# A change to a kernel

A Trainium2 kernel in raw Bass for eight cores. Each change is traced through the code before it is run; then its result is given, and at the end why.

## The inputs

From the reference program:

~~~python
D_MODEL = 1024
BATCH = 4
SEQ = 4096
DEPTH = 1
GRID_W = 64
HEAD_DIM = 64
D_ATTN = D_MODEL // 2
N_Q_HEADS = D_ATTN // HEAD_DIM
N_KV_HEADS = 2
Q_PER_KV = N_Q_HEADS // N_KV_HEADS
D_KV = N_KV_HEADS * HEAD_DIM
Q_BLOCK = 128
ROPE_THETA = 10000.0
AXIS_DIM = HEAD_DIM // 2
N_FREQ = AXIS_DIM // 2
D_LRU = D_MODEL // 2
LRU_BLOCKS = 8
LRU_BLOCK_W = D_LRU // LRU_BLOCKS
LRU_C = 8.0
CONV_W = 4
CONV_PAD = (2, 1)
N_DIR = 2
D_MIX = D_ATTN + D_LRU
D_IN = D_ATTN + 2 * D_KV + 2 * D_LRU
D_FF = 4 * D_MODEL
D_PLE = 256
NORM_EPS = 1e-6
def setup_inputs(seed: int = 0) -> dict:
    key = jax.random.key(seed)
    ks = jax.random.split(key, 24)
    f32 = jnp.float32
    nrm = lambda k, shape, s: jax.random.normal(k, shape, f32) * s
    gain = lambda k, shape: 1.0 + 0.02 * jax.random.normal(k, shape, f32)
    u = jax.random.uniform(ks[12], (DEPTH, N_DIR, D_LRU), f32, 0.9, 0.999)
    a0 = u ** (1.0 / LRU_C)
    lam = jnp.log(a0) - jnp.log1p(-a0)
    return {
        "x": nrm(ks[0], (BATCH, SEQ, D_MODEL), 1.0),
        "p": nrm(ks[1], (DEPTH, BATCH, SEQ, D_PLE), 1.0),
        "mix_norm": gain(ks[2], (DEPTH, D_MODEL)),
        "w_in": nrm(ks[3], (DEPTH, D_MODEL, D_IN), D_MODEL ** -0.5),
        "q_norm": gain(ks[4], (DEPTH, HEAD_DIM)),
        "k_norm": gain(ks[5], (DEPTH, HEAD_DIM)),
        "conv_w": nrm(ks[6], (DEPTH, CONV_W, D_LRU), CONV_W ** -0.5),
        "conv_b": nrm(ks[7], (DEPTH, D_LRU), 0.01),
        "lru_wa": nrm(ks[8], (DEPTH, N_DIR, LRU_BLOCKS, LRU_BLOCK_W, LRU_BLOCK_W), LRU_BLOCK_W ** -0.5),
        "lru_ba": nrm(ks[9], (DEPTH, N_DIR, D_LRU), 0.01),
        "lru_wx": nrm(ks[10], (DEPTH, N_DIR, LRU_BLOCKS, LRU_BLOCK_W, LRU_BLOCK_W), LRU_BLOCK_W ** -0.5),
        "lru_bx": nrm(ks[11], (DEPTH, N_DIR, D_LRU), 0.01),
        "lru_lambda": lam,
        "attn_out_norm": gain(ks[13], (DEPTH, D_ATTN)),
        "lru_out_norm": gain(ks[14], (DEPTH, D_LRU)),
        "w_out": nrm(ks[15], (DEPTH, D_MIX, D_MODEL), D_MIX ** -0.5),
        "mlp_norm": gain(ks[16], (DEPTH, D_MODEL)),
        "w_up": nrm(ks[17], (DEPTH, D_MODEL, D_FF), D_MODEL ** -0.5),
        "w_down": nrm(ks[18], (DEPTH, D_FF, D_MODEL), D_FF ** -0.5),
        "ple_norm": gain(ks[19], (DEPTH, D_MODEL)),
        "w_ple_gate": nrm(ks[20], (DEPTH, D_MODEL, D_MODEL), D_MODEL ** -0.5),
        "w_ple_proj": nrm(ks[21], (DEPTH, D_PLE, D_MODEL), D_PLE ** -0.5),
        "final_norm": gain(ks[22], (D_MODEL,)),
    }
~~~

## The kernel

This version passes the check below. Parts that the changes do not touch are left out, as marked.

~~~python
import numpy as np
import concourse.bass as bass
import concourse.mybir as mybir
from concourse.bass_utils import run_bass_kernel_spmd
F32 = mybir.dt.float32
BF16 = mybir.dt.bfloat16
ALU = mybir.AluOpType
AF = mybir.ActivationFunctionType
AX = mybir.AxisListType
D = 1024
S_FULL = 4096
TOK = 2048
D_IN = 1792
D_FF = 4096
EPS = 1e-6
# ... lines 16 to 18 left out
P_MIX, P_MLP, P_PLE, P_CONV, P_CONVB, P_LBA, P_LBX, P_LAM, P_AG, P_LG, P_FG = 0, 8, 16, 24, 44, 48, 56, 64, 72, 76, 80
M_NB, M_TMP, M_THI, M_TLO, M_HBA, M_HBX, M_HCL = 16, 17, 24, 44, 64, 72, 80
# ... lines 21 to 25 left out
    def v(self, off, dims, p0=0, np_=128):
        return bass.AP(self.ap.tensor, self.ap.offset + p0 * self.pstep + off,
                       [[self.pstep, np_]] + [list(d) for d in dims])
    def c(self, lo, hi, p0=0, np_=128):
        return self.v(lo, [[1, hi - lo]], p0, np_)
    def full(self):
        return self.c(0, self.ncols)
    def rev(self, off, n):
        return self.v(off + n - 1, [[-1, n]])
class Place:
    def __init__(self, nc, at, end):
        self.nc, self.at, self.end = nc, at, end
    def take(self, name, ncols, dt):
        t = T(self.nc, name, ncols, dt, self.at)
        self.at += (ncols * (4 if dt == F32 else 2) + 63) // 64 * 64
        assert self.at <= self.end, (name, self.at, self.end)
        return t
class Count:
    def __init__(self, sem):
        self.sem, self.n = sem, 0
    def on(self, inst):
        inst.then_inc(self.sem, 1)
        self.n += 1
        return self.n
# ... lines 50 to 63 left out
def tail_units(tb):
# ... lines 65 to 72 left out
    us += [("proj", tb, 7), ("gap", 2.5), ("hssq", tb, 2)]
    return us
COST = {"lssq": 2.0, "assq": 0.86, "out": 1.72, "hssq": 1.72, "up": 1.72, "down": 1.72, "pgate": 1.72, "proj": 0.43}
def added(tb, k):
# ... lines 77 to 83 stand in the diff
WINDOWS = [([("lssq", tb_) for tb_ in range(4)], 20, 52), (tail_units(0), 67, 131), (tail_units(1), 131, 195), (THIRD[:CUT], 195, 256)]
SLOTS = [[] for _ in range(PAIRS)]
for us_, lo_, hi_ in WINDOWS:
    costs_ = [u_[1] if u_[0] == "gap" else 0.22 if u_[0] == "hssq" and added(*u_[1:]) else COST[u_[0]] for u_ in us_]
    tot_, sum_ = sum(costs_), 0.0
    for u_, c_ in zip(us_, costs_):
# ... lines 90 to 95 stand in the diff
LAST = (REST[:4] + FOURTH[:1] + REST[4:N_DOWN] + FOURTH[1:5] + REST[N_DOWN:-1] + FOURTH[5:9] + REST[-1:] + FOURTH[9:])
BESIDE = {u_ for s_ in SLOTS for u_ in s_}
UNITS = [u_ for s_ in SLOTS for u_ in s_] + LAST
# ... lines 99 to 106 stand in the diff
        EMPTIED.append((e_, 1 + sum(1 for x_, _ in EMPTIED if x_ == e_)))
        if i_ < len(UNITS) - len(LAST):
            BANK.append(6 + k_ % 2)
        else:
            BANK.append((6, 7, 0, 1, 2, 3)[k_ % 6])
        USE_BEFORE.append(max([j_ for j_ in range(k_) if BANK[j_] == BANK[k_]] + [-1]))
# ... lines 113 to 120 left out
for u_ in UNITS:
    if piece_of(u_) is not None:
        if piece_of(u_) not in PIECES:
# ... lines 124 to 127 left out
def build_program():
    nc = bass.Bass("TRN2", target_bir_lowering=False)
    def din(name, shape):
        return nc.dram_tensor(name, list(shape), F32, kind="ExternalInput").ap()
# ... lines 132 to 134 left out
    ropeC = din("ropeC", [S_FULL, 64])
    ropeS = din("ropeS", [S_FULL, 64])
    gqk = din("gqk", [1, 256])
    prm_d = din("prm", [128, 96])
    wbd_d = din("wbd", [16 * 128, 128])
# ... lines 140 to 145 stand in the diff
    out_v = out_d.rearrange("(c p) n -> p c n", p=128)
    END = 229344
    K = Place(nc, 16512, END)
    identf = K.take("identf", 128, F32)
    identb = K.take("identb", 128, BF16)
    ones = K.take("ones", 128, BF16)
    onef = K.take("onef", 16, F32)
    prm = K.take("prm", 96, F32)
# ... lines 154 to 159 stand in the diff
    WP = K.take("WP", 2048, BF16)
    g0 = K.at
    GX = [K.take(f"GX{i}", TOK, BF16) for i in range(4)]
    pt_at = K.at
# ... lines 164 to 171 left out
    A = Place(nc, r0, END)
    XR = [A.take(f"XR{i}", 4100, BF16) for i in range(4)]
    c0 = A.at
    xT = [None, None, A.take("xT2", 8 * 512, BF16)]
    A.at += 6144
    sqx = A.take("sqx", 8 * 512, BF16)
    xT[0] = A.take("xT0", 8 * 512, BF16)
    xT[1] = A.take("xT1", 8 * 512, BF16)
    winq = A.take("winq", 8 * 768, BF16)
# ... lines 181 to 189 left out
    sstb = [A.take(f"sst{k}", 32, F32) for k in range(2)]
    colS = [A.take(f"colS{k}", 4, F32) for k in range(2)]
    colE = [A.take(f"colE{k}", 4, F32) for k in range(2)]
# ... lines 193 to 202 left out
    C = Place(nc, c0, END)
# ... lines 204 to 208 left out
    for i in range(N_SET):
        at_ = B if i < 2 else C
        if i == 2:
            set_at = C.at
# ... lines 213 to 216 left out
    HF = [C.take(f"HF{i}", 1024, F32) for i in range(2)]
    HB = C.take("HB", 2048, F32)
# ... lines 219 to 224 stand in the diff
    ring = [G.take(f"ring{i}", 4096, BF16) for i in range(N_RING)]
    H = [G.take(f"H{i}", 8 * 512, F32) for i in range(2)]
# ... lines 227 to 242 left out
    def PS(bank, off, dims, p0=0, np_=128):
        st = psf.ap[0][0]
        return bass.AP(psf.tensor, psf.offset + p0 * st + bank * 512 + off, [[st, np_]] + [list(d) for d in dims])
    def PSB(bank, off, dims, p0=0, np_=128):
        st = psb.ap[0][0]
        return bass.AP(psb.tensor, psb.offset + p0 * st + bank * 1024 + off, [[st, np_]] + [list(d) for d in dims])
    def PB(s):
        return PS(PAIR_OF[STEP[s]], 0, [[1, 1024]])
    def FB(u):
        return PS(BANK[USE[u]], 0, [[1, 512]])
    def sem(name):
        return nc.alloc_semaphore(name)
# ... lines 255 to 257 left out
    d_x0, d_xT, d_tab = [sem(f"d_x0{i}") for i in range(2)], [sem(f"d_xT{i}") for i in range(3)], [sem(f"d_tab{i}") for i in range(2)]
    s_const, s_pads, s_lam, s_msc, s_winq, s_winf, s_wing = (sem("s_const"), sem("s_pads"), sem("s_lam"), sem("s_msc"),
                                                             sem("s_winq"), sem("s_winf"), sem("s_wing"))
    q_act, q_dve, q_pool = sem("q_act"), sem("q_dve"), sem("q_pool")
    s_sqx, s_sqp, s_ssq, s_l, s_s, s_cpe, s_col = sem("s_sqx"), sem("s_sqp"), sem("s_ssq"), sem("s_l"), sem("s_s"), sem("s_cpe"), sem("s_col")
    s_tab, s_qkv, s_sq, s_vx, s_ss, s_srt, s_qn, s_qr = (sem("s_tab"), sem("s_qkv"), sem("s_sq"), sem("s_vx"),
                                                         sem("s_ss"), sem("s_srt"), sem("s_qn"), sem("s_qr"))
    s_cp, s_qt, s_qke, s_fm, s_fme = sem("s_cp"), sem("s_qt"), sem("s_qke"), sem("s_fm"), sem("s_fme")
    s_qk, s_exp, s_pv, s_ud, s_ua, s_y0, s_ysq = (sem("s_qk"), sem("s_exp"), sem("s_pv"), sem("s_ud"), sem("s_ua"),
                                                  sem("s_y0"), sem("s_ysq"))
    s_fp, s_fa, s_fd = sem("s_fp"), sem("s_fa"), sem("s_fd")
    s_dg, s_gelu, s_xcb, s_aa, s_mul, s_sqt, s_scan, s_yl, s_ylq, s_rl, s_yln = (
# ... lines 270 to 275 stand in the diff
    s_r, s_yan, s_hb, s_at, s_h2, s_gz, s_h3, s_o = (sem("s_r"), sem("s_yan"), sem("s_hb"), sem("s_at"), sem("s_h2"),
                                                    sem("s_gz"), sem("s_h3"), sem("s_o"))
# ... lines 278 to 283 stand in the diff
        @block.sync
        def _(e):
            def tabs(blk):
                sl, gl = blk % 2, blk * 512
                if blk >= 2:
                    e.wait_ge(s_tab, blk - 1)
                e.dma_start(out=tabC[sl].v(0, [[64, 4], [1, 64]]),
                            in_=ropeC[gl:gl + 512, :].rearrange("(t p) f -> p t f", p=128)).then_inc(d_tab[sl], 16)
                e.dma_start(out=tabS[sl].v(0, [[64, 4], [1, 64]]),
                            in_=ropeS[gl:gl + 512, :].rearrange("(t p) f -> p t f", p=128)).then_inc(d_tab[sl], 16)
            e.dma_start(out=prm.full(), in_=prm_d[:, :]).then_inc(d_prm, 16)
            e.dma_start(out=gq.full(), in_=gqk.partition_broadcast(128)).then_inc(d_prm, 16)
# ... lines 296 to 302 left out
            for c in range(8):
# ... lines 304 to 309 stand in the diff
                e.dma_start(out=H[tb % 2].v(0, [[512, 8], [1, 512]]),
                            in_=xT_v[:, :, tb * 512:(tb + 1) * 512]).then_inc(d_hx[tb % 2], 16)
            def stores(tb):
# ... lines 313 to 322 stand in the diff
                    e.wait_ge(d_cv[i], 16)
                if n >= N_RING:
                    e.wait_ge(s_fp, LAST_USE[PIECES[n - N_RING]] + 1)
# ... lines 326 to 331 stand in the diff
                e.wait_ge(s_o, 24 + k + 1)
# ... lines 333 to 337 left out
        def _(e):
            q = Count(q_pool)
            def x_load(blk):
                e.dma_start(out=xT[blk % 3].v(0, [[512, 8], [1, 512]]),
                            in_=xT_v[:, :, blk * 512:(blk + 1) * 512]).then_inc(d_xT[blk % 3], 16)
            def square(out, in_):
                return e.tensor_tensor(out=out, in0=in_, in1=in_, op=ALU.mult)
# ... lines 345 to 360 left out
            def squares(blk):
                e.wait_ge(d_xT[blk % 3], 16 * ((blk - 1) // 3 + 1))
                e.wait_ge(s_ssq, blk)
                for c in range(4, 8):
                    i_ = square(sqx.c(c * 512, (c + 1) * 512), xT[blk % 3].c(c * 512, (c + 1) * 512))
# ... lines 366 to 372 stand in the diff
                if t >= 2:
                    e.wait_ge(s_qr, t - 1)
# ... lines 375 to 383 left out
                e.wait_ge(q.sem, q.n)
                if o:
                    e.tensor_tensor(out=qr.v(0, [[32, 2], [64, 8], [1, 32]]), in0=sq_.v(0, [[256, 2], [32, 8], [1, 32]]),
                                    in1=t2.v(0, [[256, 2], [32, 8], [1, 32]]), op=ALU.add)
                e.tensor_tensor(out=qr.v(512, [[32, 2], [64, 2], [1, 32]]), in0=sq_.v(512, [[64, 2], [32, 2], [1, 32]]),
                                in1=t2.v(512, [[64, 2], [32, 2], [1, 32]]), op=ALU.add).then_inc(s_qr, 1)
            for t in range(32):
# ... lines 391 to 397 stand in the diff
                if t == 3:
# ... lines 399 to 402 left out
                        e.memset(XR[j].c(4098, 4100), 0.0).then_inc(s_pads, 1)
# ... lines 404 to 409 stand in the diff
                    e.wait_ge(s_qkv, 24)
# ... lines 411 to 422 left out
            def lssq(tb):
                if tb == 0:
                    e.wait_ge(s_yg, 8)
                if tb >= 2:
                    e.wait_ge(s_fp, USE["lssq", tb - 2] + 1)
# ... lines 428 to 433 stand in the diff
                e.wait_ge(s_y0, u + 1)
                square(ysq[u % 4].full(), y0[u % 4].full()).then_inc(s_ysq, 1)
            def h_sq(tb, d, k):
                if added(tb, k):
# ... lines 438 to 442 left out
                    e.wait_ge(q.sem, q.n)
# ... lines 444 to 457 left out
            def up(tb, j):
# ... lines 459 to 463 left out
            def down(tb, d, part):
# ... lines 465 to 469 left out
            def proj(tb, d):
                if d == 0:
                    e.wait_ge(s_fp, USE["hssq", tb, 1] + 1)
                e.wait_ge(s_h3, 8 * tb + d + 1)
                h_sq(tb, d, 2)
            def hssq(tb, k):
                if tb == 3 and k == 2:
                    e.wait_ge(s_r, ROOT["hssq", tb, 2])
# ... lines 478 to 484 stand in the diff
                for u in SLOTS[m] if m < PAIRS else []:
                    if u[0] in todo:
                        todo[u[0]](*u[1:])
# ... lines 488 to 491 left out
        def _(e):
            def mm(out, lhsT, rhs, start, stop):
                return e.matmul(out, lhsT=lhsT, rhs=rhs, start=start, stop=stop)
# ... lines 495 to 503 left out
            def cols(blk):
                e.wait_ge(s_l, blk + 1)
                for i in range(4):
                    i_ = mm(PS(6, i, [[1, 1]]), lb[blk % 2].c(i * 128, (i + 1) * 128, np_=1), onef.c(0, 1, np_=1), True, True)
                i_.then_inc(s_cpe, 1)
            def qk_transpose(t):
                e.wait_ge(s_qr, t + 1)
# ... lines 511 to 517 stand in the diff
            def fm_group(blk, j, n):
                if n == 0:
# ... lines 520 to 528 left out
            def qkv(t):
                blk, i = t // 4, t % 4
                x_, b0 = xT[blk % 3], (t % 2) * 2
# ... lines 532 to 534 left out
                elif i == 0:
                    e.wait_ge(d_xT[blk % 3], 16 * ((blk - 1) // 3 + 1))
                if t >= 2:
                    e.wait_ge(s_vx, t - 1)
                    e.wait_ge(s_qn, t - 1)
# ... lines 540 to 549 stand in the diff
            ssq(0)
            qkv(0)
# ... lines 552 to 578 left out
            qk_transpose(30)
            def qk(n):
# ... lines 581 to 586 stand in the diff
                            QT[qb].c(g * 512, (g + 1) * 512, p0=64 * h2, np_=64), True, True)
                i_.then_inc(s_qk, 1)
# ... lines 589 to 605 left out
            def mu(u, w, lo, rhs, start, stop):
                if u not in BESIDE:
                    return mm(FB(u), w.c(lo, lo + 128), rhs, start, stop)
                for h in range(4):
                    i_ = mm(PS(BANK[USE[u]], 0, [[1, 512]], p0=32 * h, np_=32), w.c(lo + 32 * h, lo + 32 * h + 32), rhs, start, stop)
                return i_
            def bank_free(k):
# ... lines 613 to 618 stand in the diff
                e.wait_ge(s_ylq, tb + 1)
                for cc in range(4):
                    i_ = mu(u, ones, 0, ylq[tb % 2].c(cc * 512, (cc + 1) * 512), cc == 0, cc == 3)
                i_.then_inc(s_fp, 1)
            def assq(tb):
# ... lines 624 to 646 left out
            def hssq(tb, k):
# ... lines 648 to 657 left out
            def up(tb, j):
# ... lines 659 to 667 left out
            def down(tb, d, part):
# ... lines 669 to 680 left out
            def pgate(tb, d):
# ... lines 682 to 689 left out
                i_.then_inc(s_fp, 1)
            def proj(tb, d):
# ... lines 692 to 695 left out
                    e.wait_ge(d_wp, 16)
                for c in range(2):
# ... lines 698 to 704 stand in the diff
                e.wait_ge(s_dgl, cc + 1)
                for half in range(2):
# ... lines 707 to 711 left out
            def gate(g, ty):
# ... lines 713 to 715 left out
                for half in range(2):
                    i_ = mm(PS(PAIR_OF[STEP["gate", g, ty]] + half, 0, [[1, 512]]), wbd.c(k, k + 128),
                            xcb[CONV_OF[g] % 4].c(half * 512, half * 512 + 512), True, True)
                i_.then_inc(s_rp, 1)
            for k, s in enumerate(STEPS):
# ... lines 721 to 726 stand in the diff
                elif k == 2:
                    qk_transpose(31)
# ... lines 729 to 731 left out
                elif k == 3:
                    e.wait_ge(s_qke, 32)
                    e.wait_ge(s_col, 8)
# ... lines 735 to 763 left out
        def _(e):
            q = Count(q_act)
            def act(out, in_, func, **kw):
                return e.activation(out=out, in_=in_, func=func, **kw)
            loaded = []
            def table(*names):
                if not loaded or loaded[-1] not in names:
                    e.preload_act_table_set(TABLES[names[0]])
                    loaded.append(names[0])
# ... lines 773 to 788 left out
            def logs(blk):
# ... lines 790 to 793 left out
                act(lb[blk % 2].full(), PS(6, 0, [[1, 512]]), AF.Ln, scale=1.0 / D, bias=EPS).then_inc(s_l, 1)
                e.wait_ge(s_l, blk + 1)
                act(sb[blk % 2].full(), lb[blk % 2].full(), AF.Exp, scale=-0.5).then_inc(s_s, 1)
# ... lines 797 to 806 stand in the diff
                e.wait_ge(s_qkv, t + 1)
                if t >= 2:
                    e.wait_ge(s_qr, t - 1)
                act(sqb[k].c(so, 640), PS(b0, 0, [[1, 640 - so]]), AF.Square).then_inc(s_sq, 1)
# ... lines 811 to 814 left out
                e.wait_ge(s_col, blk + 1)
# ... lines 816 to 828 stand in the diff
                e.wait_ge(s_fme, fm_before(4))
                table("gelu")
# ... lines 831 to 834 left out
            for c in range(8):
                e.wait_ge(d_wsq[c], 16)
                act(winq.c(c * 768, (c + 1) * 768), wsq[c].full(), AF.Copy, scale=prm.c(P_MIX + c, P_MIX + c + 1)).then_inc(s_winq, 1)
# ... lines 838 to 848 left out
            for t in range(32):
# ... lines 850 to 853 left out
                if t == 1:
                    for c in range(8):
                        e.wait_ge(d_wsg[c], 16)
                        act(winf.c(c * 1024 + 512, c * 1024 + 1024), wsg[c].full(), AF.Copy,
                            scale=prm.c(P_MIX + c, P_MIX + c + 1)).then_inc(s_wing, 1)
# ... lines 859 to 869 left out
            def gate(g, ty):
# ... lines 871 to 876 left out
                act((LA, LI)[ty][k].full(), PB(("gate", g, ty)), AF.Tanh, scale=0.5,
                    bias=misc.c((M_HBA, M_HBX)[ty] + col, (M_HBA, M_HBX)[ty] + col + 1)).then_inc(s_ra, 1)
            def decay(g):
# ... lines 880 to 883 left out
                act(LA[k].full(), LA[k].full(), AF.Exp, scale=misc.c(M_HCL + col, M_HCL + col + 1),
                    bias=misc.c(M_HCL + col, M_HCL + col + 1)).then_inc(s_aa, 1)
            def square(g):
                e.wait_ge(s_aa, g + 1)
                if g >= 3:
                    e.wait_ge(s_mul, g - 2)
                q.on(act(LR[g % 3].full(), LA[g % N_SET].full(), AF.Square))
                return q.n
# ... lines 892 to 911 left out
            def exp(n):
# ... lines 913 to 918 left out
                act(PT[n % 4].full(), PS(2 * (n % 2), 0, [[1, 1024]]), AF.Exp, scale=SCALE,
                    bias=misc.c(M_NB, M_NB + 1)).then_inc(s_exp, 1)
            def sums_out(u):
# ... lines 922 to 924 left out
                act(y0[u % 4].full(), PS(4, 0, [[1, 512]]), AF.Copy).then_inc(s_ua, 1)
            def lssq(tb):
                u = ("lssq", tb)
                table("ln")
                e.wait_ge(s_fp, USE[u] + 1)
                if tb >= 2:
                    e.wait_ge(s_yln, 4 * (tb - 1))
# ... lines 932 to 937 stand in the diff
                e.wait_ge(s_fa, EMPTIED[USE[u]][1])
                act(rr[ri % 2].full(), rr[ri % 2].full(), AF.Exp, scale=power).then_inc(s_r, 1)
            def assq(tb):
# ... lines 941 to 943 left out
                else:
                    e.wait_ge(s_fd, EMPTIED[USE["pgate", min(tb - 1, 1), 7]][1])
                root(("assq", tb), 0, 1.0 / 512, -0.5)
            def hssq(tb, k):
# ... lines 948 to 957 left out
            def up(tb, j):
# ... lines 959 to 963 left out
            def h_bf(tb, gcol, d):
                act(HB_[tb].c(d * 512, (d + 1) * 512), H[tb % 2].c(d * 512, (d + 1) * 512), AF.Copy,
                    scale=prm.c(gcol + d, gcol + d + 1)).then_inc(s_hb, 1)
# ... lines 967 to 975 left out
            def pgate_after(tb, d):
                e.wait_ge(s_fd, EMPTIED[USE["pgate", tb, d]][1])
                table("tanh")
                act(gz[d % 2].full(), gz[d % 2].full(), AF.Tanh, scale=0.5).then_inc(s_gz, 1)
            def proj_after(tb, d):
# ... lines 981 to 987 stand in the diff
                if m < PAIRS:
# ... lines 989 to 1000 left out
        def _(e):
            q = Count(q_dve)
            def tt(out, in0, in1, op):
                return e.tensor_tensor(out=out, in0=in0, in1=in1, op=op)
# ... lines 1005 to 1022 left out
            ts(misc.c(M_NB, M_NB + 1), misc.c(M_NB, M_NB + 1), -8.0, ALU.mult).then_inc(s_msc, 1)
            def tabs(blk):
                sl = blk % 2
                e.wait_ge(d_tab[sl], 32 * (blk // 2 + 1))
# ... lines 1027 to 1039 stand in the diff
                    e.tensor_reduce(out=sst.c(0, 8), in_=sq_.v(0, [[32, 8], [256, 2], [1, 32]]), axis=AX.XY, op=ALU.add)
                e.tensor_reduce(out=sst.c(8, 10), in_=sq_.v(512, [[32, 2], [64, 2], [1, 32]]), axis=AX.XY,
# ... lines 1042 to 1048 stand in the diff
                e.wait_ge(s_srt, t + 1)
                if o:
                    tt(qn.v(0, [[256, 2], [32, 8], [1, 32]]), PS(b0, 0, [[256, 2], [32, 8], [1, 32]]),
                       sst.v(20, [[0, 2], [1, 8], [0, 32]]), ALU.mult)
                tt(qn.v(512, [[64, 2], [32, 2], [1, 32]]), PS(b0, ko, [[64, 2], [32, 2], [1, 32]]),
                   sst.v(28, [[0, 2], [1, 2], [0, 32]]), ALU.mult).then_inc(s_qn, 1)
# ... lines 1055 to 1059 left out
                i_ = tt(sq_.v(512, [[64, 2], [32, 2], [1, 32]]), qn.v(512, [[64, 2], [32, 2], [1, 32]]),
                        GCk[sl].v(i * 64, [[32, 2], [0, 2], [1, 32]]), ALU.mult)
                if o:
# ... lines 1063 to 1069 stand in the diff
                e.wait_ge(q.sem, n_)
                tt(qr.v(512, [[32, 2], [64, 2], [1, 32]]), sq_.v(512, [[64, 2], [32, 2], [1, 32]]),
                   t2.v(512, [[64, 2], [32, 2], [1, 32]]), ALU.add).then_inc(s_qr, 1)
# ... lines 1073 to 1140 left out
            def scan(g):
# ... lines 1142 to 1149 left out
                if d == 0:
                    init = HF[0].c(1023, 1024) if p else 0.0
                    o_, a_, u_ = hf.full(), la.full(), li.full()
                else:
                    init = 0.0 if p == 3 else HB.c(1024, 1025) if p == 0 else HF[(j - 1) % 2].c(0, 1)
                    o_ = hf.rev(0, 1024) if p >= 2 else HB.rev(p * 1024, 1024)
                    a_, u_ = la.rev(0, 1024), li.rev(0, 1024)
                e.tensor_tensor_scan(out=o_, data0=a_, data1=u_, initial=init, op0=ALU.mult,
                                     op1=ALU.add).then_inc(s_scan, 1)
                if d == 0:
                    if p == 0:
                        e.wait_ge(s_rp, STEP["conv", cc * 4 + 3] + 1)
                    lo, hi = p * 1024, p * 1024 + 1024
# ... lines 1163 to 1181 left out
            for p in range(2):
                for cc in range(4):
                    lo, hi = p * 1024, p * 1024 + 1024
                    tt(YLF[cc].c(lo, hi), YLF[cc].c(lo, hi), GX[cc].c(lo, hi), ALU.mult).then_inc(s_yg, 1)
            def sums_out(u):
# ... lines 1187 to 1189 left out
                tt(dn[u % 2].c(0, 512, np_=64), PS(5, 0, [[1, 512]], np_=64), dn[u % 2].c(0, 512, p0=64, np_=64), ALU.add).then_inc(s_ud, 1)
            def recip(u, k):
# ... lines 1192 to 1196 left out
                if k == 3:
                    e.wait_ge(q.sem, q.n)
                    for i in range(4):
# ... lines 1200 to 1205 stand in the diff
                for cc in range(4):
                    stt(GX[cc].c(tb * 512, (tb + 1) * 512), YLF[cc].c(tb * 512, (tb + 1) * 512),
                        prm.c(P_LG + cc, P_LG + cc + 1), rlt[tb % 2].full(), ALU.mult, ALU.mult).then_inc(s_yln, 1)
            def assq(tb):
                if tb == 0:
                    e.wait_ge(s_yln, 16)
                e.wait_ge(s_r, ROOT["assq", tb])
                for g in range(4):
                    stt(yan[g].full(), y0[g].full(), prm.c(P_AG + g, P_AG + g + 1), rr[0].full(), ALU.mult,
                        ALU.mult).then_inc(s_yan, 1)
# ... lines 1216 to 1225 left out
            def down(tb, d, part):
# ... lines 1227 to 1238 left out
            def pgate(tb, d):
# ... lines 1240 to 1247 left out
            def proj(tb, d):
# ... lines 1249 to 1254 left out
            def hssq(tb, k):
                if k == 2:
                    e.wait_ge(s_r, ROOT["hssq", tb, 2])
                    e.wait_ge(s_h3, 8 * tb + 8)
                    if tb == 3:
                        e.wait_ge(s_fg, 8)
                        for d in range(0, 8, 2):
                            tt(fgh[d].full(), fgh[d].full(), rr[1].full(), ALU.mult).then_inc(s_o, 1)
                        return
# ... lines 1264 to 1270 stand in the diff
                if m and m % 16 == 0:
                    sums_out(m // 16 - 1)
                for u in SLOTS[m] if m < PAIRS else []:
# ... lines 1274 to 1288 left out
def _rope_tables_local(t):
# ... lines 1290 to 1298 left out
    C = np.concatenate([cs.reshape(S_FULL, 32), cs.reshape(S_FULL, 32)], axis=1)
# ... lines 1300 to 1418 left out
~~~

## The check

Each version is built for the chip and then run in the instruction-level simulator with its race detector on. The run must end, and the outputs must be finite and agree with the reference within bounds. A version can fail by a data race, a semaphore race, a deadlock, NaN or inf, wrong values, a read of memory that it has not written, or a refusal by the build. The simulator fills memory that was never written with NaN and refuses most reads of bytes that still belong to an earlier tile.

## Change 1, to the kernel above

~~~diff
--- before.py
+++ after.py
@@ -77,7 +77,7 @@
     return tb < 2 or (tb == 2 and k == 0)
 def squares_until(tb, k):
     return sum(1 if added(t_, k) else 8 for t_ in range(tb + 1))
-EMPTIES = {"lssq": "a", "assq": "a", "out": "d", "hssq": "a", "up": "a", "down": "d", "pgate": "d", "proj": "d"}
+EMPTIES = {"lssq": "a", "assq": "a", "out": "d", "hssq": "a", "up": "a", "down": "d", "pgate": "d", "proj": "d", "qp": "d", "qt": "d"}
 PAIRS = NIT // 2
 THIRD = tail_units(2)
 CUT = THIRD.index(("down", 2, 6, 0))
@@ -90,6 +90,10 @@
         if u_[0] != "gap":
             SLOTS[min(hi_ - 1, lo_ + int((hi_ - lo_) * sum_ / tot_))].append(u_)
         sum_ += c_
+for t_ in range(4, 16):
+    p_ = 9 + round(3.6 * (t_ - 4))
+    for u_, o_ in ((("qp", t_, 0), 0), (("qp", t_, 1), 1), (("qs", t_), 2), (("qn", t_), 4), (("qt", t_), 7)):
+        SLOTS[p_ + o_].append(u_)
 REST = [u_ for u_ in THIRD[CUT:] if u_[0] != "gap"]
 FOURTH = [u_ for u_ in tail_units(3) if u_[0] != "gap"]
 N_DOWN = sum(1 for u_ in REST if u_[0] == "down")
@@ -99,8 +103,8 @@
 USE, EMPTIED, BANK, USE_BEFORE = {}, [], [], []
 for i_, u_ in enumerate(UNITS):
     if u_[0] in EMPTIES:
-        if u_[0] == "down" and u_[3]:
-            USE[u_] = USE[u_[:3] + (0,)]
+        if u_[0] in ("down", "qp") and u_[-1]:
+            USE[u_] = USE[u_[:-1] + (0,)]
             continue
         USE[u_] = k_ = len(EMPTIED)
         e_ = EMPTIES[u_[0]]
@@ -140,6 +144,8 @@
     wst_d = din("wst", [20 * 128, 4096])
     w_proj = din("w_proj", [128, 2048])
     out_d = nc.dram_tensor("out", [D, TOK], F32, kind="ExternalOutput").ap()
+    wqb_d = nc.dram_tensor("wqb", [128, 4096], BF16).ap()
+    xb_d = nc.dram_tensor("xb", [3 * 128, 4096], BF16).ap()
     wbf_d = nc.dram_tensor("wbf", [20 * 128, 4096], BF16).ap()
     w_in_v = w_in.rearrange("(c p) n -> p c n", p=128)
     xT_v = xT_d.rearrange("(c p) n -> p c n", p=128)
@@ -154,6 +160,7 @@
     gq = K.take("gq", 256, F32)
     misc = K.take("misc", 96, F32)
     thb = K.take("thb", 20, BF16)
+    colQ = K.take("colQ", 16, F32)
     KT = [K.take(f"KT{i}", 512, BF16) for i in range(8)]
     VX = [K.take(f"VX{i}", 4 * 192, BF16) for i in range(8)]
     QT = [K.take(f"QT{i}", 4 * 512, BF16) for i in range(4)]
@@ -219,6 +226,17 @@
     YLF = [T(nc, f"YLF{i}", TOK, F32, r0 + i * 8256) for i in range(4)]
     ylq = [T(nc, f"ylq{i}", 4 * 512, BF16, set_at + i * 4096) for i in range(2)]
     rlt = [T(nc, f"rlt{i}", 512, F32, set_at + 8192 + i * 2048) for i in range(2)]
+    Q = Place(nc, set_at + 12288, END)
+    wq = Q.take("wq", 8 * 512, BF16)
+    xq = [Q.take(f"xq{i}", 8 * 512, BF16) for i in range(3)]
+    tqC = [Q.take(f"tqC{i}", 256, F32) for i in range(3)]
+    tqS = [Q.take(f"tqS{i}", 256, F32) for i in range(3)]
+    qf = [Q.take(f"qf{i}", 512, F32) for i in range(2)]
+    sqf = [Q.take(f"sqf{i}", 512, F32) for i in range(2)]
+    qnf = [Q.take(f"qnf{i}", 512, F32) for i in range(2)]
+    t2f = [Q.take(f"t2f{i}", 512, F32) for i in range(2)]
+    qrf = [Q.take(f"qrf{i}", 512, BF16) for i in range(3)]
+    ssf = [Q.take(f"ssf{i}", 32, F32) for i in range(2)]
     AT = T(nc, "AT", 32 * 512, BF16, r0)
     fgh = [T(nc, f"fgh{d}", 512, F32, r0 + d * 2048) for d in range(8)]
     G = Place(nc, c0, END)
@@ -270,6 +288,10 @@
         sem("s_dg"), sem("s_gelu"), sem("s_xcb"), sem("s_aa"), sem("s_mul"), sem("s_sqt"), sem("s_scan"), sem("s_yl"),
         sem("s_ylq"), sem("s_rl"), sem("s_yln"))
     s_dgl = sem("s_dgl")
+    d_wqs, d_wq = sem("d_wqs"), sem("d_wq")
+    d_xs, d_xq, d_tq = [sem(f"d_xs{i}") for i in range(3)], [sem(f"d_xq{i}") for i in range(3)], [sem(f"d_tq{i}") for i in range(3)]
+    s_tq, s_sqq, s_ssf, s_srq, s_qnq, s_cpq, s_qrq = (sem("s_tq"), sem("s_sqq"), sem("s_ssf"), sem("s_srq"), sem("s_qnq"),
+                                                      sem("s_cpq"), sem("s_qrq"))
     s_rp, s_ra, s_rd, s_yg = sem("s_rp"), sem("s_ra"), sem("s_rd"), sem("s_yg")
     d_cv = [sem(f"d_cv{i}") for i in range(20)]
     d_ring, d_hx, d_pb, d_out = [sem(f"d_ring{i}") for i in range(N_RING)], [sem(f"d_hx{i}") for i in range(2)], sem("d_pb"), sem("d_out")
@@ -278,6 +300,10 @@
     s_hs, s_fg, s_op = [sem(f"s_hs{k}") for k in range(3)], sem("s_fg"), sem("s_op")
     def own(blk):
         return blk < 4
+    def with_q(blk):
+        return blk == 0
+    def col_e(blk, i):
+        return colQ.c(4 * blk + i, 4 * blk + i + 1) if own(blk) else colE[blk % 2].c(i, i + 1)
     def fm_before(blk):
         return 8 * blk if blk <= 4 else 32 + 4 * (blk - 4)
     with nc.Block() as block:
@@ -304,6 +330,13 @@
                 e.dma_start(out=wsg[c].full(), in_=w_in_v[:, c, 1280:D_IN]).then_inc(d_wsg[c], 16)
             for blk in range(1, 8):
                 tabs(blk)
+                if blk == 1:
+                    e.wait_ge(s_winq, 8)
+                    e.dma_start(out=wqb_d[:, :].rearrange("p (c n) -> p c n", c=8),
+                                in_=winq.v(0, [[768, 8], [1, 512]])).then_inc(d_wqs, 16)
+                if blk < 4:
+                    e.wait_ge(d_xT[blk % 3], 16)
+                    e.dma_start(out=xb_d[(blk - 1) * 128:blk * 128, :], in_=xT[blk % 3].full()).then_inc(d_xs[blk - 1], 16)
             def x_load(tb):
                 if tb >= 2:
                     e.wait_ge(d_out, 8 * 16 * (tb - 1))
@@ -313,10 +346,22 @@
                 for d in range(8):
                     e.wait_ge(s_o, 8 * tb + d + 1)
                     e.dma_start(out=out_v[:, d, tb * 512:(tb + 1) * 512], in_=H[tb % 2].c(d * 512, (d + 1) * 512)).then_inc(d_out, 16)
+            e.wait_ge(s_scan, 24)
+            e.wait_ge(s_yl, 8)
+            e.wait_ge(d_wqs, 16)
+            for b in range(3):
+                e.wait_ge(d_xs[b], 16)
+            e.dma_start(out=wq.full(), in_=wqb_d[:, :]).then_inc(d_wq, 16)
+            for b in range(3):
+                lo = (b + 1) * 512
+                e.dma_start(out=xq[b].full(), in_=xb_d[b * 128:(b + 1) * 128, :]).then_inc(d_xq[b], 16)
+                e.dma_start(out=tqC[b].v(0, [[64, 4], [1, 64]]),
+                            in_=ropeC[lo:lo + 512, :].rearrange("(t p) f -> p t f", p=128)).then_inc(d_tq[b], 16)
+                e.dma_start(out=tqS[b].v(0, [[64, 4], [1, 64]]),
+                            in_=ropeS[lo:lo + 512, :].rearrange("(t p) f -> p t f", p=128)).then_inc(d_tq[b], 16)
             e.wait_ge(s_yln, 16)
-            e.wait_ge(s_scan, 24)
+            e.wait_ge(s_fp, USE["qt", 15] + 1)
             x_load(0)
-            x_load(1)
             for n, w in enumerate(PIECES):
                 tb, i = divmod(w, 20)
                 if tb == 0:
@@ -326,6 +371,8 @@
                 e.dma_start(out=ring[n % N_RING].full(), in_=wbf_d[i * 128:(i + 1) * 128, :]).then_inc(d_ring[n % N_RING], 16)
                 if i == 4 and tb:
                     stores(tb - 1)
+                if i == 4 and tb == 0:
+                    x_load(1)
                 if i == 11 and 1 <= tb < 3:
                     x_load(tb + 1)
             for k in range(4):
@@ -366,7 +413,7 @@
                 i_.then_inc(s_sqp, 1)
             def rotate(t):
                 blk, i, k = t // 4, t % 4, t % 2
-                o, sl = own(blk), blk % 2
+                o, sl = with_q(blk), blk % 2
                 sq_, qn, t2, qr = sqb[k], qnb[k], t2b[k], qrb[t % 3]
                 if i == 0:
                     e.wait_ge(s_tab, blk + 1)
@@ -391,7 +438,7 @@
                 blk, i = t // 4, t % 4
                 if 4 <= blk < 7 and i == 1:
                     squares(blk + 1)
-                if own(blk):
+                if with_q(blk):
                     rotate(t)
                 if t == 1:
                     x_load(2)
@@ -404,6 +451,8 @@
                 if i == 0 and 1 <= blk < 6:
                     e.wait_ge(s_fm, fm_before(blk))
                     e.wait_ge(s_qkv, 4 * blk)
+                    if 2 <= blk < 5:
+                        e.wait_ge(d_xs[blk - 2], 16)
                     x_load(blk + 2)
                 if t == 24:
                     e.wait_ge(s_fm, fm_before(6))
@@ -428,6 +477,22 @@
                 for cc in range(4):
                     i_ = square(ylq[tb % 2].c(cc * 512, (cc + 1) * 512), YLF[cc].c(tb * 512, (tb + 1) * 512))
                 i_.then_inc(s_ylq, 1)
+            def qp(t, part):
+                if part:
+                    e.wait_ge(s_fd, EMPTIED[USE["qp", t, 0]][1])
+                    square(sqf[t % 2].full(), qf[t % 2].full()).then_inc(s_sqq, 1)
+            def qn(t):
+                blk, i, k = t // 4, t % 4, t % 2
+                e.wait_ge(s_tq, blk)
+                e.wait_ge(s_qnq, t - 3)
+                q.on(e.tensor_tensor(out=t2f[k].v(0, [[256, 2], [32, 8], [1, 32]]), in0=qnf[k].v(256, [[-256, 2], [32, 8], [1, 32]]),
+                                     in1=tqS[blk - 1].v(i * 64, [[32, 2], [0, 8], [1, 32]]), op=ALU.mult))
+                if t >= 7:
+                    e.wait_ge(s_fp, USE["qt", t - 3] + 1)
+                e.wait_ge(s_cpq, t - 3)
+                e.wait_ge(q.sem, q.n)
+                e.tensor_tensor(out=qrf[t % 3].v(0, [[32, 2], [64, 8], [1, 32]]), in0=sqf[k].v(0, [[256, 2], [32, 8], [1, 32]]),
+                                in1=t2f[k].v(0, [[256, 2], [32, 8], [1, 32]]), op=ALU.add).then_inc(s_qrq, 1)
             def y_sq(u):
                 if u >= 4:
                     e.wait_ge(s_fp, USE["assq", u // 4 - 1] + 1)
@@ -478,7 +543,7 @@
                     e.wait_ge(s_fg, 8)
                     for d in range(1, 8, 2):
                         e.tensor_tensor(out=fgh[d].full(), in0=fgh[d].full(), in1=rr[1].full(), op=ALU.mult).then_inc(s_op, 1)
-            todo = {"lssq": lssq, "out": out, "up": up, "down": down, "proj": proj, "hssq": hssq}
+            todo = {"lssq": lssq, "out": out, "up": up, "down": down, "proj": proj, "hssq": hssq, "qp": qp, "qn": qn}
             for m in range(PAIRS + 3):
                 if m >= 18 and (m - 18) % 16 == 0:
                     y_sq((m - 18) // 16)
@@ -511,7 +576,7 @@
                 if t >= 1:
                     e.wait_ge(s_qke, t)
                 qr = qrb[t % 3]
-                if own(t // 4):
+                if with_q(t // 4):
                     for g in range(4):
                         e.transpose(out=PSB(7, g * 128, [[1, 128]]), in_=qr.c(g * 128, (g + 1) * 128), identity=identb.full())
                 e.transpose(out=PSB(7, 512, [[1, 128]]), in_=qr.c(512, 640), identity=identb.full()).then_inc(s_qt, 1)
@@ -540,10 +605,10 @@
                 for c in range(8):
                     if t == 0:
                         e.wait_ge(s_winq, c + 1)
-                    if own(blk):
+                    if with_q(blk):
                         mm(PS(b0, 0, [[1, 512]]), x_.c(c * 512 + i * 128, c * 512 + (i + 1) * 128),
                            winq.c(c * 768, c * 768 + 512), c == 0, c == 7)
-                    i_ = mm(PS(b0 + own(blk), 0, [[1, 256]]), x_.c(c * 512 + i * 128, c * 512 + (i + 1) * 128),
+                    i_ = mm(PS(b0 + with_q(blk), 0, [[1, 256]]), x_.c(c * 512 + i * 128, c * 512 + (i + 1) * 128),
                             winq.c(c * 768 + 512, c * 768 + 768), c == 0, c == 7)
                 i_.then_inc(s_qkv, 1)
             e.wait_ge(s_const, 1)
@@ -581,6 +646,8 @@
                 qb, g, kt = n // 128, (n // 32) % 4, n % 32
                 if n >= 2:
                     e.wait_ge(s_exp, n - 1)
+                if n == 128:
+                    e.wait_ge(s_fd, EMPTIED[USE["qt", 15]][1])
                 for h2 in range(2):
                     i_ = mm(PS(2 * (n % 2) + h2, 0, [[1, 512]]),
                             KT[kt // 4].c((kt % 4) * 128, (kt % 4 + 1) * 128, p0=64 * h2, np_=64),
@@ -613,6 +680,24 @@
                 if USE_BEFORE[k] >= 0:
                     by, n = EMPTIED[USE_BEFORE[k]]
                     e.wait_ge(s_fa if by == "a" else s_fd, n)
+            def qp(t, part):
+                u, blk, i = ("qp", t, part), t // 4, t % 4
+                if part == 0:
+                    bank_free(USE[u])
+                    e.wait_ge(d_wq, 16)
+                    e.wait_ge(d_xq[blk - 1], 16)
+                for c in range(4 * part, 4 * part + 4):
+                    i_ = mu(u, xq[blk - 1], c * 512 + i * 128, wq.c(c * 512, (c + 1) * 512), c == 0, c == 7)
+                if part:
+                    i_.then_inc(s_fp, 1)
+            def qt(t):
+                u = ("qt", t)
+                bank_free(USE[u])
+                e.wait_ge(s_qrq, t - 3)
+                for g in range(4):
+                    i_ = e.transpose(out=PSB(BANK[USE[u]], g * 128, [[1, 128]]), in_=qrf[t % 3].c(g * 128, (g + 1) * 128),
+                                     identity=identb.full())
+                i_.then_inc(s_fp, 1)
             def lssq(tb):
                 u = ("lssq", tb)
                 bank_free(USE[u])
@@ -698,7 +783,7 @@
                     i_ = mu(u, WP, d * 256 + c * 128, pb.c(c * 512, (c + 1) * 512), c == 0, c == 1)
                 i_.then_inc(s_fp, 1)
             todo = {"lssq": lssq, "assq": assq, "out": out, "hssq": hssq, "up": up,
-                    "down": down, "pgate": pgate, "proj": proj}
+                    "down": down, "pgate": pgate, "proj": proj, "qp": qp, "qt": qt}
             def conv(n):
                 cc, p = n // 4, 3 - n % 4
                 e.wait_ge(s_dg, cc + 1)
@@ -721,6 +806,7 @@
                 if k == 0:
                     e.wait_ge(s_fme, 48)
                     e.wait_ge(s_pads, 4)
+                    e.wait_ge(d_wqs, 16)
                 elif k == 1:
                     e.wait_ge(s_vx, 31)
                     e.wait_ge(s_qn, 31)
@@ -797,10 +883,11 @@
             def columns(blk):
                 e.wait_ge(s_cpe, blk + 1)
                 act(colS[blk % 2].full(), PS(6, 0, [[1, 4]]), AF.Exp, scale=-0.5)
-                act(colE[blk % 2].full(), PS(6, 0, [[1, 4]]), AF.Exp, bias=float(np.log(EPS))).then_inc(s_col, 1)
+                act(colQ.c(4 * blk, 4 * blk + 4) if own(blk) else colE[blk % 2].full(), PS(6, 0, [[1, 4]]), AF.Exp,
+                    bias=float(np.log(EPS))).then_inc(s_col, 1)
             def part1(t):
                 blk, i, k = t // 4, t % 4, t % 2
-                o = own(blk)
+                o = with_q(blk)
                 b0 = (t % 2) * 2
                 so, lo = (0, 0) if o else (512, 8)
                 vo = 640 if o else 128
@@ -816,13 +903,13 @@
                 act(VX[blk].v(i * 192, [[128, 2], [1, 64]]), PS(b0, vo, [[64, 2], [1, 64]]), AF.Copy,
                     scale=colS[blk % 2].c(i, i + 1)).then_inc(s_vx, 1)
                 e.wait_ge(s_ss, t + 1)
-                q.on(act(sstb[k].c(10 + lo, 20), sstb[k].c(lo, 10), AF.Ln, scale=1.0 / 64, bias=colE[blk % 2].c(i, i + 1)))
+                q.on(act(sstb[k].c(10 + lo, 20), sstb[k].c(lo, 10), AF.Ln, scale=1.0 / 64, bias=col_e(blk, i)))
                 e.wait_ge(q.sem, q.n)
                 act(sstb[k].c(20 + lo, 30), sstb[k].c(10 + lo, 20), AF.Exp, scale=-0.5).then_inc(s_srt, 1)
             def part2(t):
                 blk, i = t // 4, t % 4
                 e.wait_ge(s_qt, t + 1)
-                if own(blk):
+                if with_q(blk):
                     act(QT[blk].v(i * 128, [[512, 4], [1, 128]]), PSB(7, 0, [[128, 4], [1, 128]]), AF.Copy)
                 act(KT[blk].c(i * 128, (i + 1) * 128), PSB(7, 512, [[1, 128]]), AF.Copy).then_inc(s_qke, 1)
             def gelu():
@@ -932,6 +1019,15 @@
                 act(rlt[tb % 2].full(), FB(u), AF.Ln, scale=1.0 / 512, bias=EPS).then_inc(s_fa, 1)
                 e.wait_ge(s_fa, EMPTIED[USE[u]][1])
                 act(rlt[tb % 2].full(), rlt[tb % 2].full(), AF.Exp, scale=-0.5).then_inc(s_rl, 1)
+            def qs(t):
+                k = t % 2
+                table("ln")
+                e.wait_ge(s_ssf, t - 3)
+                if t >= 6:
+                    e.wait_ge(s_qnq, t - 5)
+                q.on(act(ssf[k].c(8, 16), ssf[k].c(0, 8), AF.Ln, scale=1.0 / 64, bias=colQ.c(t, t + 1)))
+                e.wait_ge(q.sem, q.n)
+                act(ssf[k].c(16, 24), ssf[k].c(8, 16), AF.Exp, scale=-0.5).then_inc(s_srq, 1)
             def root(u, ri, scale, power):
                 e.wait_ge(s_fp, USE[u] + 1)
                 act(rr[ri % 2].full(), FB(u), AF.Ln, scale=scale, bias=EPS).then_inc(s_fa, 1)
@@ -981,7 +1077,7 @@
                 if tb == 3:
                     e.wait_ge(s_h3, 8 * tb + d + 1)
                     act(fgh[d].full(), H[1].c(d * 512, (d + 1) * 512), AF.Copy, scale=prm.c(P_FG + d, P_FG + d + 1)).then_inc(s_fg, 1)
-            todo = {"lssq": lssq, "assq": assq, "hssq": hssq, "up": up}
+            todo = {"lssq": lssq, "assq": assq, "hssq": hssq, "up": up, "qs": qs}
             after = {"out": out_after, "down": down_after, "pgate": pgate_after, "proj": proj_after}
             before = None
             for m in range(PAIRS + 1):
@@ -1027,13 +1123,13 @@
                 if blk >= 2:
                     e.wait_ge(s_qr, 4 * (blk - 1))
                 tC, tS = tabC[sl].v(0, [[64, 4], [1, 64]]), tabS[sl].v(0, [[64, 4], [1, 64]])
-                if own(blk):
+                if with_q(blk):
                     tt(GCq[sl].v(0, [[64, 4], [1, 64]]), tC, gq.v(0, [[0, 4], [1, 64]]), ALU.mult)
                     tt(GSq[sl].v(0, [[64, 4], [1, 64]]), tS, gq.v(64, [[0, 4], [1, 64]]), ALU.mult)
                 tt(GCk[sl].v(0, [[64, 4], [1, 64]]), tC, gq.v(128, [[0, 4], [1, 64]]), ALU.mult)
                 tt(GSk[sl].v(0, [[64, 4], [1, 64]]), tS, gq.v(192, [[0, 4], [1, 64]]), ALU.mult).then_inc(s_tab, 1)
             def part1(t):
-                o, k = own(t // 4), t % 2
+                o, k = with_q(t // 4), t % 2
                 sq_, sst = sqb[k], sstb[k]
                 e.wait_ge(s_sq, t + 1)
                 if o:
@@ -1042,7 +1138,7 @@
                                 op=ALU.add).then_inc(s_ss, 1)
             def part2(t):
                 blk, i, k = t // 4, t % 4, t % 2
-                o, sl = own(blk), blk % 2
+                o, sl = with_q(blk), blk % 2
                 b0 = (t % 2) * 2
                 ko = 512 if o else 0
                 sq_, qn, sst = sqb[k], qnb[k], sstb[k]
@@ -1063,7 +1159,7 @@
                     i_.then_inc(s_cp, 1)
                     return
                 t2, qr = t2b[k], qrb[t % 3]
-                e.wait_ge(s_qr, max(t - 1, 16))
+                e.wait_ge(s_qr, max(t - 1, 4))
                 n_ = q.on(tt(t2.v(512, [[64, 2], [32, 2], [1, 32]]), qn.v(576, [[-64, 2], [32, 2], [1, 32]]),
                              GSk[sl].v(i * 64, [[32, 2], [0, 2], [1, 32]]), ALU.mult))
                 e.wait_ge(s_qt, t - 2)
@@ -1200,6 +1296,41 @@
                         y_ = y0[u % 4].c(0, 512, p0=32 * i, np_=32)
                         i_ = tt(y_, y_, d_.c(0, 512, p0=32 * (i // 2), np_=32), ALU.mult)
                     i_.then_inc(s_y0, 1)
+            def qp(t, part):
+                if part:
+                    if t >= 6:
+                        e.wait_ge(s_sqq, t - 5)
+                    e.wait_ge(s_fp, USE["qp", t, 0] + 1)
+                    e.tensor_copy(out=qf[t % 2].full(), in_=FB(("qp", t, 0))).then_inc(s_fd, 1)
+            def qs(t):
+                k = t % 2
+                if t % 4 == 0:
+                    b = t // 4 - 1
+                    e.wait_ge(d_tq[b], 32)
+                    for t_, o in ((tqC[b], 0), (tqS[b], 64)):
+                        i_ = tt(t_.v(0, [[64, 4], [1, 64]]), t_.v(0, [[64, 4], [1, 64]]), gq.v(o, [[0, 4], [1, 64]]), ALU.mult)
+                    i_.then_inc(s_tq, 1)
+                if t >= 6:
+                    e.wait_ge(s_srq, t - 5)
+                e.wait_ge(s_sqq, t - 3)
+                e.tensor_reduce(out=ssf[k].c(0, 8), in_=sqf[k].v(0, [[32, 8], [256, 2], [1, 32]]), axis=AX.XY,
+                                op=ALU.add).then_inc(s_ssf, 1)
+            def qn(t):
+                blk, i, k = t // 4, t % 4, t % 2
+                e.wait_ge(s_tq, blk)
+                e.wait_ge(s_srq, t - 3)
+                if t >= 6:
+                    e.wait_ge(s_qrq, t - 5)
+                tt(qnf[k].v(0, [[256, 2], [32, 8], [1, 32]]), qf[k].v(0, [[256, 2], [32, 8], [1, 32]]),
+                   ssf[k].v(16, [[0, 2], [1, 8], [0, 32]]), ALU.mult).then_inc(s_qnq, 1)
+                e.wait_ge(s_qnq, t - 3)
+                tt(sqf[k].v(0, [[256, 2], [32, 8], [1, 32]]), qnf[k].v(0, [[256, 2], [32, 8], [1, 32]]),
+                   tqC[blk - 1].v(i * 64, [[32, 2], [0, 8], [1, 32]]), ALU.mult).then_inc(s_cpq, 1)
+            def qt(t):
+                u, blk, i = ("qt", t), t // 4, t % 4
+                e.wait_ge(s_fp, USE[u] + 1)
+                e.tensor_copy(out=QT[blk].v(i * 128, [[512, 4], [1, 128]]),
+                              in_=PSB(BANK[USE[u]], 0, [[128, 4], [1, 128]])).then_inc(s_fd, 1)
             def lssq(tb):
                 e.wait_ge(s_rl, tb + 1)
                 e.wait_ge(s_yg, 8)
@@ -1264,7 +1395,7 @@
                     for d in range(8):
                         stt(h(tb, d), h(tb, d), prm.c(P_FG + d, P_FG + d + 1), rr[1].full(), ALU.mult, ALU.mult).then_inc(s_o, 1)
             todo = {"lssq": lssq, "assq": assq, "out": out,
-                    "down": down, "pgate": pgate, "proj": proj, "hssq": hssq}
+                    "down": down, "pgate": pgate, "proj": proj, "hssq": hssq, "qp": qp, "qs": qs, "qn": qn, "qt": qt}
             after = {"up": up_after}
             before = None
             for m in range(PAIRS + 2):
~~~

### Trace

1. The diff in order.
 - `EMPTIES` gains "qp" and "qt", both "d".
 - Slots gain qp/qs/qn/qt for tiles 4 to 15.
 - `USE` of a second qp part aliases the first.
 - DRAM `wqb`, `xb`; `colQ` in K (64 B); Place Q at `set_at + 12288`; new semaphores; `with_q`, `col_e`.
 - sync stashes winq and xT, reloads them later, and moves `x_load(1)`.
 - Pool: an extra wait before `x_load`, plus `qp` and `qn`.
 - PE: `qp`, `qt`, a wait at `n == 128`, a wait on `d_wqs` at step 0.
 - ACT: `columns`, `qs`.
 - DVE: `qp`, `qs`, `qn`, `qt`; `max(t - 1, 4)`.

2. Slots by hand. p for t = 4..15 is 9, 13, 16, 20, 23, 27, 31, 34, 38, 41, 45, 49. Tile 4 has qp at 9 and 10, qs 11, qn 13, qt 16; tile 15 ends with qt at 56. The lssq units, equal cost over 20..52, sit at 20, 28, 36, 44 and come first in their slot. USE starts qp4=0 (bank 6), qp5=1 (7), qt4=2 (6), qp6=3 (7), lssq0=4 (6), qt5=5 (7), qp7=6 (6). There are 24 new uses, a multiple of 2 and of 6, so the later bank sequence is unchanged.

3. Do `s_fd` increments follow USE order, although qp takes its number in part 0 and increments in part 1? A qt between the two parts would need p values 6 apart. Two-step gaps are 7 or 8. At a gap of 7, qt(t-2) shares the slot of qp(t) part 0 and is appended earlier. The order holds.

4. Does `s_fp` keep that order? Slot 28 holds lssq1, then qp9 part 1, while qp9 part 0 is in slot 27. So USE[qp9]=k and USE[lssq1]=k+1, yet PE increments for lssq1 first. DVE's `e.wait_ge(s_fp, USE["qp", t, 0] + 1)` would then pass at k+1 with qp9 unfinished. DVE's slot 28, however, runs `lssq(1)` first, which waits `s_rl >= 2`. ACT makes that only after `e.wait_ge(s_fp, USE[u] + 1)` = k+2, which is qp9's part 1. The copy is therefore ordered behind the last matmul. PE's part 1 waits for nothing of DVE's, so no cycle forms. The other part 1 slots (10, 14, 17, 21, 24, 32, 35, 39, 42, 46, 50) miss every lssq slot.

5. First use of banks 6 and 7 has `USE_BEFORE` -1. Can it meet earlier users? qp4 waits `d_wq`, issued only after `s_scan` 24 (8 forward plus 16 backward scans) and `s_yl` 8, so gate and transpose evacuations are behind it. qp5 follows on PE. Each qp opens with `c == 0` as start, which the Trainium skill says clears bits for its bank and quadrants; nothing else touches that bank before part 1.

6. The stash. sync waits `d_xT[blk % 3] >= 16` for blk 1, 2, 3. Block 0 uses another semaphore, as `squares` shows: for blk 3 its value is 16*((3-1)//3+1) = 16. Overwrites: `x_load(4)` replaces xT[1] after `d_xs[0]`; `x_load(5)` replaces xT[2] after `d_xs[1]`; `x_load(6)` replaces xT[0] after `d_xs[2]`. All three match. sync reaches each stash with only `s_tab` 1 and 2, which do not depend on Pool's later x_loads. The DRAM reads follow `d_wqs` and all three `d_xs`; the skill says a DMA that reads another's output needs that full-count wait. `wqb` column c*512+n matches `wq.c(c * 512, ...)`.

7. Dropping Q for blocks 1 to 3. For t >= 4 `part1` uses so=512, lo=8, vo=128, and PE writes at `b0 + 0`, the old path of blocks 4 to 7. `s_qr` now comes from Pool for t<4 and DVE from t=4; `max(t - 1, 4)` holds DVE until Pool's fourth. Does `GCq` for other blocks still have a reader? Only `rotate` with `with_q`, so no.

8. Buffer reuse in the new chain, t against t-2.
 - qf: DVE waits `s_sqq >= t-5`, the square of t-2.
 - ssf: the reduce waits `s_srq >= t-5`; ACT waits `s_qnq >= t-5`.
 - qnf: waits `s_qrq >= t-5`.
 - sqf: Pool's square waits for qp(t)'s copy, which follows DVE's `qt(t-2)`, itself behind `s_qrq`.
 - qrf, three deep: waits qt(t-3).
 - Read-after-write on one engine is covered by `s_qnq`, `q.sem` and `s_srq` waits.
 - tqC/tqS: both DMAs give 32, then `s_tq` is waited by DVE and Pool.
 - Pool operands are all SBUF; PSUM is read by DVE with one PSUM input.
 - `colQ.c(t, t+1)` is written by `columns` for blk<4 and never reused.

9. Deadlock. PE stalls at slot 9 for scans; these precede DVE's slot loop and need no attention output. Pool's `y_sq(0)` at m=18 needs y0. The ranges PAIRS+2 for DVE and PAIRS+3 for Pool put y0 at about DVE m=17, and DVE up to there needs only Pool slots up to 17. qs6 at 18 needs Pool's slot 17. PE's qt5 at slot 20 needs DVE slot 17. `qk(128)` belongs to pair 64, past slot 56, so its wait on qt15 sits behind qt15 on PE. qb 1 to 3 therefore read QT only after DVE has written it.

10. Space and overlays. ylq takes 8192 B and rlt 4096 B, so Q starts exactly at their end. Q needs 8192 + 24576 + 6144 + 16384 + 3072 + 256 = 58624 B. `set_at` and the other Places are left out, so the total cannot be formed. H and ring, laid from c0, may overlie Q: `x_load(0)` now waits `USE["qt", 15] + 1`, by which time wq, xq and qrf are all read. Ring loads and `x_load(1)` come later on sync.

11. The winq stash is a new reader of memory reused after the projection. PE step 0 waits `d_wqs`, so conv and gate outputs lie behind it. Whether an earlier writer, such as the diagonals, lies over winq stands in left-out lines; the same holds for where y0, ysq and dn lie against Q.

12. Weighing. The one real disorder, slot 28, is closed by DVE's `lssq(1)` waiting `s_rl`. The riskiest new access is that copy of qp9's bank, closed by ACT's wait at k+2. What remains are unseen placements. The forecast is that the version passes, with some doubt about overlays.

Verdict before the run: it passes the check (chance of passing: 70 in 100).

### Result

The version passed the check. It also gave the right result on a Trainium2 chip.

## Why change 1 passed

A near version failed with a semaphore race:

~~~text
SemaphoreRace: Pool (I-643) waits for semaphore $187 d_xs >= 16, which can be met by SP (I-285) (incremented it to 16) and also by SP (I-295) (incremented it to 48): on hardware the wait may pass after either.
~~~

From that version to this one (the hunks that bear on the fault; 2 others are left out):

~~~diff
--- before.py
+++ after.py
@@ -289,5 +289,6 @@
         sem("s_ylq"), sem("s_rl"), sem("s_yln"))
     s_dgl = sem("s_dgl")
-    d_wqs, d_xs, d_wq, d_xq, d_tq = sem("d_wqs"), sem("d_xs"), sem("d_wq"), [sem(f"d_xq{i}") for i in range(3)], sem("d_tq")
+    d_wqs, d_wq = sem("d_wqs"), sem("d_wq")
+    d_xs, d_xq, d_tq = [sem(f"d_xs{i}") for i in range(3)], [sem(f"d_xq{i}") for i in range(3)], [sem(f"d_tq{i}") for i in range(3)]
     s_tq, s_sqq, s_ssf, s_srq, s_qnq, s_cpq, s_qrq = (sem("s_tq"), sem("s_sqq"), sem("s_ssf"), sem("s_srq"), sem("s_qnq"),
                                                       sem("s_cpq"), sem("s_qrq"))
@@ -336,5 +337,5 @@
                 if blk < 4:
                     e.wait_ge(d_xT[blk % 3], 16)
-                    e.dma_start(out=xb_d[(blk - 1) * 128:blk * 128, :], in_=xT[blk % 3].full()).then_inc(d_xs, 16)
+                    e.dma_start(out=xb_d[(blk - 1) * 128:blk * 128, :], in_=xT[blk % 3].full()).then_inc(d_xs[blk - 1], 16)
             def x_load(tb):
                 if tb >= 2:
@@ -349,5 +350,6 @@
             e.wait_ge(s_yl, 8)
             e.wait_ge(d_wqs, 16)
-            e.wait_ge(d_xs, 48)
+            for b in range(3):
+                e.wait_ge(d_xs[b], 16)
             e.dma_start(out=wq.full(), in_=wqb_d[:, :]).then_inc(d_wq, 16)
             for b in range(3):
@@ -451,5 +453,5 @@
                     e.wait_ge(s_qkv, 4 * blk)
                     if 2 <= blk < 5:
-                        e.wait_ge(d_xs, 16 * (blk - 1))
+                        e.wait_ge(d_xs[blk - 2], 16)
                     x_load(blk + 2)
                 if t == 24:
~~~

Each of the three stash copies reads an `xT` slot that Pool later reloads. `xT[1]` is stashed for block 1 and refilled by `x_load(4)`. The line that holds Pool back is `e.wait_ge(d_xs[blk - 2], 16)`, and it is sound because `.then_inc(d_xs[blk - 1], 16)` gives each copy its own semaphore. Only one DMA ever raises it, so 16 can mean only that this copy has landed.

The near version put all three copies on one `d_xs`, and Pool waited for `16 * (blk - 1)`, which is 16 at `blk == 2`. SP waits for `s_tab` and `d_xT` between the copies, never for an earlier copy to finish. The message says Pool's wait for 16 can be met by SP I-285 and also by SP I-295. It names no lines, but the counts 16 and 48 are those of the first and third copies in program order, the stashes of blocks 1 and 3.

The deciding rule is in the Trainium skill's DMA page and agrees with the message: DMAs in flight together on one semaphore can fill each other's count, so a wait for less than their total does not show which has landed; the page's cure is to give each in-flight buffer its own. With the shared semaphore `x_load(4)` could have overwritten `xT[1]` while its stash was still reading it. SP's former wait for 48 was the full total of the three. It is now three waits for 16.

The trace in hindsight. The forecast was right. Step 6 decided it: it paired each reload with its own stash semaphore, blocks 4, 5 and 6 with `d_xs[0]`, `d_xs[1]` and `d_xs[2]`. It did not ask what a shared count would have allowed.

Step 6 is false in "with only `s_tab` 1 and 2": sync also waits for `s_winq` 8 and a `d_xT` count of 16, and the third stash needs Pool's `x_load(3)`. That load waits for no stash, so no cycle follows. Step 7's "Only `rotate`" is not shown: no printed line reads `GCq`, and DVE's `part2`, which multiplies by `GCk`, may read it as well.

Steps 10 and 11 rested on left-out placements. The pass settles their overlay doubts for the simulator; the reported chip run gave the right result.

To carry over. When a change adds several DMAs that may be in flight together and a consumer must know that one particular transfer has finished, check that no other unordered transfer raises the semaphore it waits on; on a shared semaphore a wait for less than the full total of all of them is free of that doubt only where each increment that it does not count is ordered after the wait or after the increments that it counts.
